# A change to a kernel

A Trainium2 kernel in Tile. Each change is traced through the code before it is run; then its result is given, and at the end why.

## The inputs

From the reference program:

~~~python
D_MODEL = 1024
BATCH = 1
SEQ = 256
DEPTH = 2
GRID_W = 64
CTX_LEN = 256
N_MIXERS = 3
NORM_EPS = 1e-6
ATTN_HEADS = 8
ATTN_KV_HEADS = 2
ATTN_HEAD_DIM = D_MODEL // ATTN_HEADS
ATTN_GROUP = ATTN_HEADS // ATTN_KV_HEADS
ROPE_THETA = 10000.0
Q_BLOCK = 128
S5_GROUP = 16
S5_GROUPS = D_MODEL // S5_GROUP
S5_STATE = 64
S5_CHUNK = 128
S5_DT_MIN = 1e-3
S5_DT_MAX = 1e-1
SSD_INNER = 2 * D_MODEL
SSD_HEAD_DIM = 64
SSD_HEADS = SSD_INNER // SSD_HEAD_DIM
SSD_GROUPS = 4
SSD_HEADS_PER_GROUP = SSD_HEADS // SSD_GROUPS
SSD_STATE = 128
SSD_CONV = 5
SSD_CHUNK = 128
SSD_CONV_CH = SSD_INNER + 2 * SSD_GROUPS * SSD_STATE
SSD_PROJ = SSD_INNER + SSD_CONV_CH + 2 * SSD_HEADS
SSD_DT_MIN = 1e-3
SSD_DT_MAX = 1e-1
MOE_GROUPS = 4
MOE_EXPERTS_PER_GROUP = 8
MOE_EXPERTS = MOE_GROUPS * MOE_EXPERTS_PER_GROUP
MOE_TOP_K = 2
MOE_HIDDEN = 256
kernel_name = 'hybrid_gqa_s5_ssd_hmoe_prefix_dit'
~~~

The reference program's inputs, by name, type and shape:

~~~text
x: float32 [1, 256, 1024]
c: float32 [1, 1024]
ctx: float32 [1, 256, 1024]
c_ctx: float32 [1024]
mod_w: float32 [2, 1024, 6144]
mod_b: float32 [2, 6144]
norm1_g: float32 [2, 1024]
norm2_g: float32 [2, 1024]
attn_w_qkv: float32 [1, 1024, 1536]
attn_q_gain: float32 [1, 128]
attn_k_gain: float32 [1, 128]
attn_w_o: float32 [1, 1024, 1024]
s5_a_re: float32 [1, 2, 64, 64]
s5_a_im: float32 [1, 2, 64, 64]
s5_log_dt: float32 [1, 2, 64]
s5_b_re: float32 [1, 2, 64, 64, 16]
s5_b_im: float32 [1, 2, 64, 64, 16]
s5_c_re: float32 [1, 2, 64, 16, 64]
s5_c_im: float32 [1, 2, 64, 16, 64]
s5_d: float32 [1, 1024]
s5_w_glu: float32 [1, 1024, 2048]
s5_b_glu: float32 [1, 2048]
ssd_w_in: float32 [0, 1024, 5184]
ssd_conv_w: float32 [0, 5, 3072]
ssd_conv_b: float32 [0, 3072]
ssd_dt_bias: float32 [0, 2, 32]
ssd_a_log: float32 [0, 2, 32]
ssd_d: float32 [0, 32]
ssd_norm_g: float32 [0, 2048]
ssd_w_out: float32 [0, 2048, 1024]
moe_w_group: float32 [2, 1024, 4]
moe_b_group: float32 [2, 4]
moe_w_router: float32 [2, 1024, 32]
moe_b_router: float32 [2, 32]
moe_w_gate: float32 [2, 32, 1024, 256]
moe_w_up: float32 [2, 32, 1024, 256]
moe_w_down: float32 [2, 32, 256, 1024]
~~~

## The kernel

This version passes the check below. Parts that the changes do not touch are left out, as marked.

~~~python
import math
from contextlib import ExitStack
import numpy as np
import concourse.bass as bass
import concourse.tile as tile
from concourse import mybir
F32 = mybir.dt.float32
BF = mybir.dt.bfloat16
I32 = mybir.dt.int32
AF = mybir.ActivationFunctionType
OP = mybir.AluOpType
AX = mybir.AxisListType
PSUM = bass.MemoryType.PSUM
DRAM = bass.MemoryType.DRAM
D = 1024
KT = 8
HD = 128
# ... lines 18 to 21 left out
class Core:
    def __init__(self, ctx, tc, a, ring_bufs):
        self.tc, self.nc, self.a, self.ctx = tc, tc.nc, a, ctx
        self.flip = 0
        nc = self.nc
        self.cp = ctx.enter_context(tc.tile_pool(name="const", bufs=1))
        self.ring = ctx.enter_context(tc.tile_pool(name="ring", bufs=ring_bufs))
        self.dp = ctx.enter_context(tc.tile_pool(name="dram", bufs=1, space=DRAM))
        cp = self.cp
        self.ident = cp.tile([128, 128], F32, name="ident")
        jp = cp.tile([128, 128], F32, name="jp")
        nc.gpsimd.iota(jp, pattern=[[1, 128]], base=0, channel_multiplier=-1,
                       allow_small_or_imprecise_dtypes=True)
        nc.vector.tensor_scalar(self.ident, jp, 0.0, None, op0=OP.is_equal)
        self.before = cp.tile([128, 128], BF, name="before")
        nc.vector.tensor_scalar(self.before, jp, 0.0, None, op0=OP.is_gt)
# ... lines 38 to 45 left out
    def fetch(self, src, n):
        t = self.ring.tile([128, SLOTF], F32, name="ring", tag="ring").rearrange("p (k n) -> p k n", k=n)
        self.nc.sync.dma_start(t, src)
        return t
    def evac(self, out, in_):
        self.flip ^= 1
        if self.flip:
            self.nc.vector.tensor_copy(out, in_)
        else:
            self.nc.scalar.activation(out, in_, AF.Copy)
class Mod:
    def __init__(self, core):
        self.core, self.psum = core, None
        nc, cp, a = core.nc, core.cp, core.a
        self.cT = cp.tile([128, KT, 32], F32, name="cT")
        nc.vector.memset(self.cT, 0.0)
        cc = cp.tile([128, 2, KT], F32, name="cc")
        nc.scalar.dma_start(cc[:, 0, :], a["c"].rearrange("o (p k) -> p (o k)", p=128))
        nc.scalar.dma_start(cc[:, 1, :], a["c_ctx"].rearrange("(p k) -> p k", p=128))
        nc.scalar.activation(self.cT[:, :, 0:2].rearrange("p k j -> p j k"), cc, AF.Silu)
        self.bank, self.tiles, self.sb = {}, {}, {}
        self.bias(0, 0)
    def load(self, i, ch):
        c = self.core
        for q in range(4):
            n = D * ch + 256 * q
            self.tiles[i, ch, q] = c.fetch(c.a["mod_w"][i].rearrange("(p k) n -> p k n", p=128)[:, :, n:n + 256], KT)
    def chunk(self, i, ch):
        c = self.core
        nc = c.nc
        b, half = ch // 2, ch % 2
        if half == 0:
            self.bank[i, b] = self.psum.tile([128, 512], F32, name="gv", tag="gv")
        for k in range(KT):
            for q in range(4):
                nc.tensor.matmul(self.bank[i, b][32 * q:32 * q + 32, 256 * half:256 * half + 256],
                                 self.cT[:, k, :], self.tiles[i, ch, q][:, k, :],
                                 start=(k == 0), stop=(k == KT - 1), skip_group_check=True)
        if half:
            mb = self.sb[i, b]
            nc.vector.tensor_add(mb, mb, self.bank[i, b])
            if b or i:
                for j in range(2):
                    dst = c.mv[i, j, 2048 * b:2048 * b + 2048].rearrange("(h q n) -> q h n", h=2, q=4)
                    nc.gpsimd.dma_start(dst, mb[j:j + 97:32, :].rearrange("q (h n) -> q h n", h=2))
            if (i, b) != (1, 2):
                self.bias(i + (b + 1) // 3, (b + 1) % 3)
    def bias(self, i, b):
# ... lines 94 to 101 left out
    def columns(self, i, g, name):
# ... lines 103 to 109 left out
        nc.vector.scalar_tensor_tensor(col[:, 1, :, 0:2], col[:, 1, :, 0:2], 1.0,
                                       gg[:, :, None].to_broadcast([128, KT, 2]), op0=OP.add, op1=OP.mult)
        return col
    def row(self, i, j, ch, out):
        c = self.core
        c.nc.gpsimd.dma_start(out, c.mv[i, j:j + 1, ch * D:ch * D + D].to_broadcast([128, D]))
def rstd(c, out, ss, n):
    nc = c.nc
    w = out.shape[1]
# ... lines 119 to 192 stand in the diff
                        nc.scalar.activation(uT[:, kk, s], p[:, s], AF.Identity, bias=col[:, 0, kk, j:j + 1],
                                             scale=col[:, 1, kk, j:j + 1])
                    else:
                        nc.vector.tensor_scalar(uT[:, kk, s], p[:, s], col[:, 1, kk, j:j + 1], col[:, 0, kk, j:j + 1],
# ... lines 197 to 203 stand in the diff
            i = 1 if b == 2 else 0
            acc = bank("acc")
# ... lines 206 to 220 stand in the diff
            else:
                s5 = sq.rearrange("p h (a s f) -> p h a s f", a=2, s=2)
                q5 = q.rearrange("p h (a s f) -> p h a s f", a=2, s=2)
                sn = tab[:, t - 2, 1, i, :].rearrange("p (a s f) -> p a s f", a=2, s=2)
                for w in range(2):
                    nc.vector.tensor_mul(s5[:, :, :, w, :], q5[:, :, :, 1 - w, :],
                                         sn[:, None, :, w, :].to_broadcast([128, n, 2, 32]))
                nc.vector.tensor_mul(q, q, tab[:, t - 2, 0, i:i + 1, :].to_broadcast([128, n, HD]))
                nc.vector.tensor_add(q, q, sq)
            rot[t, b] = q
        qT = {}
        def turn_k(t):
            p = bank("pt")
            for g in range(2):
# ... lines 235 to 241 stand in the diff
            c.evac(x, p.rearrange("p (h d) -> p h d", h=4))
            qT[t, g] = x
# ... lines 244 to 277 stand in the diff
        def out(t):
            j = 1 if t < 2 else 0
            acc = [bank("acc") for _ in range(2)]
            for h in range(8):
# ... lines 282 to 296 stand in the diff
                scores((n - 3) % 4, (n - 3) // 4)
# ... lines 298 to 317 stand in the diff
        self.c, self.layer, self.tiles_j, self.wk, self.ps = c, layer, tiles, wk, ps
        tiles = self.tiles = [n for n, _ in tiles]
        self.nt = nt = len(tiles)
        nc, a, i = c.nc, c.a, layer
        self.ts = c.dp.tile([128 * nt, D], F32, name=f"ts{i}")
        self.tab = c.dp.tile([ROUNDS * 2048, 1], I32, name=f"tab{i}")
        self.ys = c.dp.tile([2048, D], F32, name=f"ys{i}")
        self.wr = wk.tile([128, KT, 64], F32, name="wr")
# ... lines 326 to 331 left out
        fill = wk.tile([128, ROUNDS * 16], I32, name="fill")
# ... lines 333 to 335 left out
        self.st = wk.tile([128, 2], F32, name="st")
# ... lines 337 to 349 left out
        nc.gpsimd.iota(self.tok, pattern=[[128, nt]], base=0, channel_multiplier=1)
    def bank(self, tag, bufs):
        return self.ps.tile([128, 512], F32, name=tag, tag=tag, bufs=bufs)
# ... lines 353 to 364 left out
        c, nc, wk = self.c, self.c.nc, self.wk
        h = c.h[self.tiles[n]]
        shift, scale, _ = self.scale_rows(j)
        t = wk.tile([128, D], F32, name="t", tag="t4", bufs=4)
        nc.scalar.activation(t, h, AF.Square, accum_out=self.st[:, 0:1])
# ... lines 370 to 384 left out
        lg = wk.tile([128, 128], F32, name="lg", tag="lg")
# ... lines 386 to 390 left out
        c, nc, wk, nt = self.c, self.c.nc, self.wk, self.nt
        V = nc.vector
        def new(name, *shape, dt=F32):
            return wk.tile([128, *shape], dt, name=name)
# ... lines 395 to 409 left out
        V.tensor_reduce(gw, gx, axis=AX.X, op=OP.add)
# ... lines 411 to 415 left out
        V.tensor_reduce(em, el, axis=AX.X, op=OP.max)
        V.tensor_tensor(el, el, bc(em[:, :, None], nt, 8), op=OP.subtract)
        nc.scalar.activation(el, el, AF.Exp)
        V.tensor_reduce(esum, el, axis=AX.X, op=OP.add)
# ... lines 420 to 423 left out
        m2, o2 = first_max(el, self.pref8, 8, "b")
        self.w = w = new("w", 2, nt)
        den = new("den", nt)
        V.tensor_tensor(den, m1, m2, op=OP.add)
# ... lines 428 to 448 left out
        V.tensor_scalar(self.rounds, cnt, 63.0, None, op0=OP.add)
        V.tensor_scalar(self.rounds, self.rounds, 6, None, op0=OP.arith_shift_right)
# ... lines 451 to 461 left out
        inr, pi, rf = new("inr", 2, nt), new("pi", 2, nt, dt=I32), new("rf", 2, nt)
        V.tensor_scalar(inr, pe[:, 0], 64.0, None, op0=OP.is_lt)
        V.tensor_tensor(w, w, inr, op=OP.mult)
        V.tensor_copy(pi, pe[:, 0])
        V.tensor_scalar(pi, pi, 63, None, op0=OP.bitwise_and)
# ... lines 467 to 520 left out
    def weights(self, e, fetch=None):
        a, i = self.c.a, self.layer
        fetch = fetch or self.c.fetch
# ... lines 524 to 549 left out
    def overflow(self):
        c, nc, a, i, wk = self.c, self.c.nc, self.c.a, self.layer, self.wk
        V = nc.vector
        n = nc.values_load(self.rounds[0:1, 0:1], min_val=1, max_val=ROUNDS)
        with c.tc.For_i(1, n, 1) as r:
            with c.tc.For_i(0, NE, 1) as e:
# ... lines 556 to 567 left out
                for t, (n_, j) in enumerate(self.tiles_j):
                    sel = wk.tile([128, 128], F32, name="osel")
                    nc.gpsimd.iota(iota, pattern=[[1, 128]], base=128 * t, channel_multiplier=0,
                                   allow_small_or_imprecise_dtypes=True)
# ... lines 572 to 580 left out
    def combine(self, n, j):
        c, nc, wk = self.c, self.c.nc, self.wk
# ... lines 583 to 585 left out
        for k in range(2):
            t = wk.tile([128, D], F32, name="yg", tag="t4", bufs=4)
            nc.gpsimd.indirect_dma_start(
                out=t, out_offset=None, in_=self.ys,
                in_offset=bass.IndirectOffsetOnAxis(ap=self.yrow[:, k, n:n + 1], axis=0),
                bounds_check=2047, oob_is_err=False)
            y.append(t)
        nc.vector.tensor_scalar(y[0], y[0], self.w[:, 0, n:n + 1], None, op0=OP.mult)
        nc.vector.scalar_tensor_tensor(y[0], y[1], self.w[:, 1, n:n + 1], y[0], op0=OP.mult, op1=OP.add)
        nc.vector.tensor_mul(y[0], y[0], gate)
        nc.vector.tensor_add(h, h, y[0])
TWO_PI = 2.0 * math.pi
C1 = 6.28125
# ... lines 599 to 611 stand in the diff
        self.wd = dp.tile([n, 128, CH * 2 * 128], F32, name="s5w")
# ... lines 613 to 628 stand in the diff
            V.tensor_scalar(t, x, -87.0, None, op0=OP.is_gt)
            V.tensor_scalar(r, x, -87.0, 88.0, op0=OP.max, op1=OP.min)
            V.tensor_scalar(n, r, 1.0 / math.log(2.0), MAGIC, op0=OP.mult, op1=OP.add)
            V.tensor_scalar(n, n, MAGIC, None, op0=OP.subtract)
            for k in (LN2_HI, math.log(2.0) - LN2_HI):
                V.scalar_tensor_tensor(r, n, -k, r, op0=OP.mult, op1=OP.add)
            q = new("q")
            V.tensor_scalar(q, r, 1.0 / 40320.0, None, op0=OP.mult)
            for k in (5040.0, 720.0, 120.0, 24.0, 6.0, 2.0, 1.0):
                V.scalar_tensor_tensor(q, q, 1.0 / k, r, op0=OP.add, op1=OP.mult)
            V.tensor_scalar(n.bitcast(I32), n, 127.0, 8388608.0, op0=OP.add, op1=OP.mult)
            V.tensor_mul(n, n, t)
            if less1 is not None:
                V.tensor_mul(r, q, n)
                V.scalar_tensor_tensor(less1, n, -1.0, r, op0=OP.add, op1=OP.add)
            V.scalar_tensor_tensor(out, q, 1.0, n, op0=OP.add, op1=OP.mult)
# ... lines 645 to 661 stand in the diff
        V.tensor_scalar(cs, cm1, 1.0, None, op0=OP.add)
# ... lines 663 to 676 stand in the diff
        V.tensor_mul(coef[1], ab[1], are)
        V.tensor_mul(t, nr, aim)
# ... lines 679 to 685 stand in the diff
            V.tensor_copy(pw[i][:, 1], ab[i])
# ... lines 687 to 798 stand in the diff
        self.us = c.dp.tile([512, D], F32, name="s5u")
    def bank(self, tag, bufs):
        return self.ps.tile([128, 512], F32, name=tag, tag=tag, bufs=bufs)
    def t4(self, name):
        return self.wk.tile([128, D], F32, name=name, tag="t4", bufs=7)
    def inputs(self):
        c, nc, wk = self.c, self.c.nc, self.wk
        g = self.t4("g1")
# ... lines 807 to 814 left out
        st = wk.tile([128, 4, 2], F32, name="st")
        for t in range(4):
            shift, scale = rows[1 if t < 2 else 0]
# ... lines 818 to 829 left out
        blocks = self.us.rearrange("(b j) d -> b j d", j=8)
# ... lines 831 to 834 left out
    def load(self, n):
        c, nc, par = self.c, self.c.nc, self.par
        v = c.fetch(par.vd[n].rearrange("p (g n) -> p g n", g=CH), CH).rearrange("p g (i n) -> p g i n", i=2)
        w = c.fetch(par.wd[n].rearrange("p (g n) -> p g n", g=CH), CH).rearrange("p g (i n) -> p g i n", i=2)
        if n % 2 == 0:
            self.T = c.ring.tile([128, SLOTF], F32, name="ring", tag="ring").rearrange("p (g n) -> p g n", g=16)
            for j in range(8):
                o = 16 * (7 - j)
                nc.sync.dma_start(self.T[16 * j:16 * j + 16], par.kd[:, CH * n:CH * n + 16, o:o + 128])
        er = self.wk.tile([128, 3 * CH * 64], F32, name="er", tag="er", bufs=2)
        nc.sync.dma_start(er, par.ed[n])
        return v, w, self.T[:, CH * (n % 2):CH * (n % 2) + CH], er
    def first(self, n, L):
        c, nc, wk = self.c, self.c.nc, self.wk
        V, G = nc.vector, nc.gpsimd
        v, w, T, er = L
# ... lines 851 to 863 left out
        vp = [self.bank("v", 4) for _ in range(2)]
# ... lines 865 to 869 left out
        cs, sn = er[:, 0:512], er[:, 512:1024]
        t = [wk.tile([128, 512], F32, name=f"t{i}", tag=f"t{i}", bufs=2) for i in range(4)]
        V.tensor_tensor(t[0], vp[0], cs, op=OP.mult)
        V.tensor_tensor(t[1], vp[1], sn, op=OP.mult)
        G.tensor_tensor(t[0], t[0], t[1], op=OP.add)
        V.tensor_tensor(t[2], vp[1], cs, op=OP.mult)
        V.tensor_tensor(t[3], vp[0], sn, op=OP.mult)
        G.tensor_tensor(t[2], t[2], t[3], op=OP.subtract)
        rho = wk.tile([128, CH, 64], F32, name="rho", tag="rho", bufs=2)
# ... lines 879 to 887 left out
        R = [er[:, 1024 + 256 * i:1280 + 256 * i].rearrange("p (g k) -> p g k", g=CH) for i in range(2)]
# ... lines 889 to 910 left out
    def run(self):
        c, nc, wk = self.c, self.c.nc, self.wk
# ... lines 913 to 917 left out
        L, S = {}, {}
# ... lines 919 to 942 left out
        bias = [self.t4("bg") for _ in range(2)]
        for k in range(2):
            nc.gpsimd.dma_start(bias[k], c.a["s5_b_glu"][0:1, D * k:D * k + D].to_broadcast([128, D]))
        m2 = self.t4("m2")
        c.mod.row(1, 0, 2, m2)
        for cb in range(2):
            s = slice(512 * cb, 512 * cb + 512)
            for m in range(2):
# ... lines 951 to 958 left out
                for k in range(2):
                    nc.vector.tensor_add(t[k], o[k], bias[k][:, s])
                nc.scalar.activation(t[1], t[1], AF.Sigmoid)
                nc.vector.tensor_mul(t[0], t[0], t[1])
                nc.vector.tensor_mul(t[0], t[0], m2[:, s])
                h = c.h[2 + m][:, s]
                nc.vector.tensor_add(h, h, t[0])
# ... lines 966 to 990 stand in the diff
            for t in range(4):
                nc.sync.dma_start(a["h2"][128 * t:128 * t + 128], c.h[t])
            return
        with tc.tile_pool(name="s5", bufs=1) as wk, tc.tile_pool(name="s5_ps", bufs=1, space=PSUM) as ps:
            S5(c, par, wk, ps).run()
# ... lines 996 to 999 left out
        with tc.tile_pool(name="moe1", bufs=1) as wk, tc.tile_pool(name="moe1_ps", bufs=1, space=PSUM) as ps:
# ... lines 1001 to 1008 left out
    for n, (_, j) in enumerate(tiles):
# ... lines 1010 to 1013 left out
    for n, (_, j) in enumerate(tiles):
# ... lines 1015 to 1027 left out
    tab = np.stack([np.cos(ang), np.sin(ang) * sign]).astype(np.float32)
    tab = tab.reshape(2, 32, 8, HD).transpose(0, 2, 1, 3).reshape(2, 2, 128, HD)
    arrays["rope"] = np.ascontiguousarray(np.broadcast_to(tab.transpose(2, 1, 0, 3)[:, :, :, None], (128, 2, 2, 2, HD)))
    lane = lambda x: x[0].transpose(0, 2, 1).reshape(128, NG)
# ... lines 1032 to 1035 left out
    cm = [inputs[n][0].transpose(0, 3, 1, 2).reshape(128, NG, 16) for n in ("s5_c_re", "s5_c_im")]
# ... lines 1037 to 1051 left out
~~~

## The check

Each version is built for the chip and then run in the instruction-level simulator with its race detector on. The run must end, and the outputs must be finite and agree with the reference within bounds. A version can fail by a data race, a semaphore race, a deadlock, NaN or inf, wrong values, a read of memory that it has not written, or a refusal by the build. The simulator fills memory that was never written with NaN and refuses most reads of bytes that still belong to an earlier tile. Tile gives a tile its slot at its first write; tiles of one tag take their slots in the order in which the code first writes them, while other ready work may be reordered; a deadlock over slots is found when the kernel is built.

## Change 1, to the kernel above

~~~diff
--- before.py
+++ after.py
@@ -119,74 +119,93 @@
     v = c.small.tile([128, 16], F32, name="rs", tag="rs", bufs=3)[:, 0:w]
     nc.vector.tensor_scalar(v, ss, 1.0 / n, EPS, op0=OP.mult, op1=OP.add)
     nc.gpsimd.tensor_tensor(out, v, c.mhalf[:, 0:w], op=OP.pow)
-def attention(c, mod):
+class Steps:
+    def __init__(self, *gens):
+        self.gens = list(gens)
+    @property
+    def done(self):
+        return not self.gens
+    def __call__(self, n=1):
+        for _ in range(n):
+            while self.gens:
+                try:
+                    next(self.gens[0])
+                    break
+                except StopIteration:
+                    self.gens.pop(0)
+    def finish(self):
+        while not self.done:
+            self()
+def attention(c, mod, par):
     nc, tc, a = c.nc, c.tc, c.a
     with ExitStack() as ctx:
         wk = ctx.enter_context(tc.tile_pool(name="att", bufs=1))
+        pk = ctx.enter_context(tc.tile_pool(name="s5par", bufs=1, side="right"))
         ps = ctx.enter_context(tc.tile_pool(name="att_ps", bufs=1, space=PSUM))
+        early = ExitStack()
+        ek = early.enter_context(tc.tile_pool(name="early", bufs=1, side="right"))
         mod.psum = ps
-        BUFS = {"acc": 2, "sc": 3, "pt": 2}
+        BUFS = {"acc": 2, "sc": 2, "pt": 2, "kp": 1}
         def bank(tag):
             return ps.tile([128, 512], F32, name=tag, tag=tag, bufs=BUFS[tag])
-        def t4(name="t4"):
-            return wk.tile([128, D], F32, name=name, tag="t4", bufs=5)
-        mod.load(0, 0)
         lat = a["x"][0].rearrange("(b i) d -> i b d", i=8)
         for t in range(2):
             nc.sync.dma_start(c.h[t], a["ctx"][0, 128 * t:128 * t + 128])
         for t in range(2):
             for i in range(4):
                 nc.sync.dma_start(c.h[2 + t][32 * i:32 * i + 32], lat[4 * t + i])
-        mod.load(0, 1)
+        for ch in range(2):
+            mod.load(0, ch)
         w = a["attn_w_qkv"][0].rearrange("(p k) n -> p k n", p=128)
         wq = {}
         for n in (2, 0, 1):
             wq[n] = [c.fetch(w[:, 4 * s:4 * s + 4, 512 * n:512 * n + 512], 4) for s in range(2)]
-        for ch in range(2, 4):
+        for ch in range(2, 6):
             mod.load(0, ch)
         w = a["attn_w_o"][0].rearrange("(h p) n -> p h n", p=128)
         wo = [c.fetch(w[:, 2 * s:2 * s + 2], 2) for s in range(4)]
-        for ch in range(4, 6):
-            mod.load(0, ch)
         for ch in range(6):
             mod.load(1, ch)
-        c.prefetch()
-        tab = wk.tile([128, 2, 2, 2, HD], F32, name="tab")
+        par.setup(pk, ek)
+        bg = Steps(par.phases(), par.work(lambda: bank("pt"), lambda: bank("kp")))
         gb = wk.tile([128, 2, HD], F32, name="gb")
         gs = wk.tile([128, 2, HD], F32, name="gs")
+        tab = wk.tile([128, 2, 2, 2, HD], F32, name="tab")
         for i, n in enumerate(("attn_q_gain", "attn_k_gain")):
             nc.scalar.dma_start(gb[:, i, :], a[n].to_broadcast([128, HD]))
         nc.scalar.dma_start(tab, a["rope"])
+        st = wk.tile([128, 4, 4], F32, name="st")
+        hn = wk.tile([128, KT, 512], F32, name="hn", tag="oT").rearrange("p (t k) n -> p t (k n)", t=4)
+        hr = []
+        for t in range(4):
+            x = hn[:, t]
+            nc.scalar.activation(x, c.h[t], AF.Square, accum_out=st[:, t, 0:1])
+            rstd(c, st[:, t, 1:2], st[:, t, 0:1], D)
+            nc.vector.tensor_scalar(x, c.h[t], st[:, t, 1:2], None, op0=OP.mult)
+            hr.append(x)
         nc.vector.tensor_scalar(gb[:, 0, :], gb[:, 0, :], HD ** -0.5, None, op0=OP.mult)
         g5 = gb.rearrange("p q (a s f) -> p (q a) s f", a=2, s=2)
         o5 = gs.rearrange("p q (a s f) -> p (q a) s f", a=2, s=2)
         for s in range(2):
             nc.vector.tensor_copy(o5[:, :, s, :], g5[:, :, 1 - s, :])
         for ti in range(2):
-            nc.vector.tensor_mul(tab[:, ti, 0], tab[:, ti, 0], gb)
-            nc.vector.tensor_mul(tab[:, ti, 1], tab[:, ti, 1], gs)
-        uT = wk.tile([128, KT, 512], F32, name="uT", tag="uo", bufs=2)
-        st = wk.tile([128, 4, 4], F32, name="st")
-        hr = []
-        for t in range(4):
-            x = t4("hr")
-            nc.scalar.activation(x, c.h[t], AF.Square, accum_out=st[:, t, 0:1])
-            rstd(c, st[:, t, 1:2], st[:, t, 0:1], D)
-            nc.vector.tensor_scalar(x, c.h[t], st[:, t, 1:2], None, op0=OP.mult)
-            hr.append(x)
+            nc.gpsimd.tensor_mul(tab[:, ti, 0], tab[:, ti, 0], gb)
+            nc.gpsimd.tensor_mul(tab[:, ti, 1], tab[:, ti, 1], gs)
+        bg(8)
         mod.chunk(0, 0)
+        uT = wk.tile([128, KT, 512], F32, name="uT", tag="uT")
         raw = []
         for k in range(KT):
-            if k == 6:
+            if k == 7:
                 mod.chunk(0, 1)
                 col = mod.columns(0, a["norm1_g"][0], "col0")
-            p = bank(("acc", "sc", "pt", "sc", "acc", "pt", "sc", "acc")[k])
+            p = bank(("acc", "sc", "pt", "sc", "acc", "pt", "kp", "acc")[k])
             raw.append(p)
             for t in range(4):
                 nc.tensor.transpose(p[:, 128 * t:128 * t + 128], hr[t][:, k::KT], c.ident)
-            if k < 6:
+            if k < 7:
                 continue
-            for kk in (range(7) if k == 6 else (7,)):
+            for kk in range(8):
                 p = raw[kk]
                 for j, s in ((1, slice(0, 256)), (0, slice(256, 512))):
                     if j:
@@ -197,7 +216,7 @@
                                                 op0=OP.mult, op1=OP.add)
         kT = wk.tile([128, 2, 512], F32, name="kT")
         vv = wk.tile([128, 4, 256], F32, name="vv")
-        oT = wk.tile([128, KT, 512], F32, name="oT", tag="uo", bufs=2)
+        oT = wk.tile([128, KT, 512], F32, name="oT", tag="oT")
         rot = {}
         def project(t, b):
             n = 2 if b == 2 else 4
@@ -206,15 +225,16 @@
             for k in range(KT):
                 nc.tensor.matmul(acc, uT[:, k, 128 * t:128 * t + 128], wq[b][k // 4][:, k % 4, :],
                                  start=(k == 0), stop=(k == KT - 1))
-            q = wk.tile([128, 4, HD], F32, name="qk", tag="qk", bufs=4)[:, 0:n]
+            q = wk.tile([128, 4, HD], F32, name="qk", tag="qk", bufs=3)[:, 0:n]
             sq = wk.tile([128, 4, HD], F32, name="sq", tag="sq", bufs=2)[:, 0:n]
             nr = wk.tile([128, 4], F32, name="nr", tag="nr", bufs=2)[:, 0:n]
+            nc.scalar.activation(sq.rearrange("p h d -> p (h d)"), acc[:, 0:128 * n], AF.Square)
             nc.scalar.activation(q.rearrange("p h d -> p (h d)"), acc[:, 0:128 * n], AF.Copy)
+            nc.vector.tensor_reduce(nr, sq, axis=AX.X, op=OP.add)
+            rstd(c, nr, nr, HD)
             if b == 2:
                 nc.vector.tensor_copy(vv[:, t, :], acc[:, 256:512])
-            nc.scalar.activation(sq.rearrange("p h d -> p (h d)"), acc[:, 0:128 * n], AF.Square)
-            nc.vector.tensor_reduce(nr, sq, axis=AX.X, op=OP.add)
-            rstd(c, nr, nr, HD)
+            bg(1)
             nc.vector.tensor_mul(q, q, nr[:, :, None].to_broadcast([128, n, HD]))
             if t < 2:
                 nc.vector.tensor_mul(q, q, gb[:, i:i + 1, :].to_broadcast([128, n, HD]))
@@ -235,7 +255,7 @@
                 nc.tensor.transpose(p[:, 128 * g:128 * g + 128], rot[t, 2][:, g, :], c.ident)
             c.evac(kT[:, :, 128 * t:128 * t + 128], p[:, 0:256].rearrange("p (h d) -> p h d", h=2))
         def turn_q(t, g):
-            x = wk.tile([128, 4, HD], F32, name="qT", tag="qT", bufs=3)
+            x = lk.tile([128, 4, HD], F32, name="qT", tag="qT", bufs=3)
             p = bank("pt")
             for h in range(4):
                 nc.tensor.transpose(p[:, 128 * h:128 * h + 128], rot[t, g][:, h, :], c.ident)
@@ -244,34 +264,41 @@
         P = {}
         def scores(t, g):
             nk = 256 if t < 2 else 512
-            mx = wk.tile([128, 4, 3], F32, name="mx", tag="mx", bufs=3)
+            mx = lk.tile([128, 4, 3], F32, name="mx", tag="mx", bufs=3)
             for h in range(4):
                 s = bank("sc")
                 nc.tensor.matmul(s[:, 0:nk], qT[t, g][:, h, :], kT[:, g, 0:nk], start=True, stop=True)
                 if h % 2 == 0:
-                    pr2 = t4("pr")
+                    pr2 = lk.tile([128, D], F32, name="pr", tag="pr", bufs=4)
                 pr = pr2[:, 512 * (h % 2):512 * (h % 2) + 512]
                 nc.vector.tensor_reduce(mx[:, h, 0:1], s[:, 0:nk], axis=AX.X, op=OP.max, negate=True)
                 nc.scalar.activation(pr[:, 0:nk], s[:, 0:nk], AF.Exp, bias=mx[:, h, 0:1], accum_out=mx[:, h, 1:2])
-                nc.vector.reciprocal(mx[:, h, 2:3], mx[:, h, 1:2])
+                P[t, g, h] = pr
+                bg(1)
+            nc.vector.reciprocal(mx[:, :, 2], mx[:, :, 1])
+            for h in range(4):
+                pr = P[t, g, h]
                 nc.vector.tensor_scalar(pr[:, 0:nk], pr[:, 0:nk], mx[:, h, 2:3], None, op0=OP.mult)
-                P[t, g, h] = pr
         def values(t, g):
             nk = 2 if t < 2 else 4
             pts = []
-            for kt in range(nk):
-                p = bank("pt")
-                for h in range(4):
-                    nc.tensor.transpose(p[:, 128 * h:128 * h + 128], P[t, g, h][:, 128 * kt:128 * kt + 128], c.ident)
-                x = wk.tile([128, 512], F32, name="pT", tag="pT", bufs=4)
-                c.evac(x, p)
-                pts.append(x)
-            o = bank("acc")
-            for kt in range(nk):
-                nc.tensor.matmul(o, vv[:, kt, 128 * g:128 * g + 128], pts[kt], start=(kt == 0), stop=(kt == nk - 1))
+            for kt in range(nk + 1):
+                if kt < nk:
+                    p = bank("pt")
+                    for h in range(4):
+                        nc.tensor.transpose(p[:, 128 * h:128 * h + 128], P[t, g, h][:, 128 * kt:128 * kt + 128], c.ident)
+                    x = lk.tile([128, 512], F32, name="pT", tag="pT", bufs=3)
+                    c.evac(x, p)
+                    pts.append(x)
+                if kt == 1:
+                    bg(1)
+                    o = bank("acc")
+                if kt:
+                    k = kt - 1
+                    nc.tensor.matmul(o, vv[:, k, 128 * g:128 * g + 128], pts[k], start=(k == 0), stop=(k == nk - 1))
             c.evac(oT[:, 4 * g:4 * g + 4, 128 * t:128 * t + 128], o.rearrange("p (h q) -> p h q", h=4))
         def rows():
-            m2 = wk.tile([128, 2, D], F32, name="m2", tag="uo", bufs=2)
+            m2 = wk.tile([128, KT, 512], F32, name="m2", tag="uT").rearrange("p (j q) n -> p j (q n)", j=4)
             for j in range(2):
                 mod.row(0, j, 2, m2[:, j, :])
             return m2
@@ -282,15 +309,25 @@
                 for n in range(2):
                     nc.tensor.matmul(acc[n], oT[:, h, 128 * t:128 * t + 128], wo[h // 2][:, h % 2, 512 * n:512 * n + 512],
                                      start=(h == 0), stop=(h == 7))
-            y = t4("y")
+                if h % 2:
+                    bg(1)
+            y = m2[:, 2 + t % 2]
             for n in range(2):
                 s = slice(512 * n, 512 * n + 512)
                 nc.vector.tensor_mul(y[:, s], acc[n], m2[:, j, s])
             nc.gpsimd.tensor_add(c.h[t], c.h[t], y)
         for t in range(4):
             project(t, 2)
-        fill = {8: [lambda: mod.chunk(0, 2)], 9: [lambda: mod.chunk(0, 3), lambda: out(0)],
-                10: [lambda: out(1)], 11: [lambda: mod.chunk(0, 4), lambda: out(2)]}
+            if t:
+                turn_k(t - 1)
+            bg(2)
+        while len(bg.gens) > 1:
+            bg(1)
+        early.close()
+        lk = ctx.enter_context(tc.tile_pool(name="late", bufs=1, side="right", reuse_waits="tile"))
+        fill = {4: [lambda: mod.chunk(0, 2)], 6: [lambda: mod.chunk(0, 3)],
+                8: [lambda: mod.chunk(0, 4)], 9: [lambda: mod.chunk(0, 5), lambda: out(0)],
+                10: [lambda: out(1)], 11: [lambda: out(2)]}
         m2 = None
         for n in range(12):
             if 0 <= n - 3 < 8:
@@ -298,20 +335,21 @@
             if n < 8:
                 project(n % 4, n // 4)
             if n == 0:
-                for t in range(4):
-                    turn_k(t)
+                turn_k(3)
             for f in fill.get(n, []):
                 f()
                 if n == 9 and m2 is None:
                     m2 = rows()
             if 0 <= n - 2 < 8:
                 turn_q((n - 2) % 4, (n - 2) // 4)
+            bg(2)
             if 0 <= n - 4 < 8:
                 values((n - 4) % 4, (n - 4) // 4)
-        mod.chunk(0, 5)
+            bg(1)
         out(3)
         for ch in range(6):
             mod.chunk(1, ch)
+        bg.finish()
 ROUNDS = 8
 class Moe:
     def __init__(self, c, layer, tiles, wk, ps):
@@ -599,13 +637,14 @@
 C2 = float(np.float32(TWO_PI - C1))
 C3 = TWO_PI - C1 - C2
 PI_LO = 3.1415925
+HALF_LO = 0.49999997
 MAGIC = 12582912.0
 LN2_HI = 0.693359375
 NG = 64
 CH = 8
 class S5Params:
-    def __init__(self, c, wk, ps):
-        self.c, self.wk, self.ps = c, wk, ps
+    def __init__(self, c):
+        self.c = c
         dp = c.dp
         n = NG // CH
         self.vd = dp.tile([n, 128, CH * 2 * 128], F32, name="s5v")
@@ -613,16 +652,15 @@
         self.ed = dp.tile([n, 128, 3 * CH * 64], F32, name="s5e")
         self.kd = dp.tile([16, NG, 240], F32, name="s5k")
         self.rho8 = c.cp.tile([128, NG], F32, name="rho8")
-    def bank(self, tag, bufs):
-        return self.ps.tile([128, 512], F32, name=tag, tag=tag, bufs=bufs)
-    def setup(self):
-        c, nc, wk = self.c, self.c.nc, self.wk
+        self.lane = c.small.tile([128, 3, NG], F32, name="lane")
+        c.nc.scalar.dma_start(self.lane, c.a["s5_lane"])
+    def setup(self, wk, tmp):
+        self.wk, self.tmp = wk, tmp
+        c, nc = self.c, self.c.nc
         V, A = nc.vector, nc.scalar
-        p = wk.tile([128, 3, NG], F32, name="lane")
-        A.dma_start(p, c.a["s5_lane"])
-        are, aim, dt = p[:, 0], p[:, 1], p[:, 2]
-        def new(name):
-            return wk.tile([128, NG], F32, name=name, tag=name)
+        are, aim, dt = (self.lane[:, i] for i in range(3))
+        def new(name, pool=tmp):
+            return pool.tile([128, NG], F32, name=name, tag=name)
         x, r, n, t = new("x"), new("r"), new("n"), new("t")
         rho, sn, cs, em = new("rho"), new("sn"), new("cs"), new("em")
         def exp(x, out, less1=None):
@@ -645,17 +683,29 @@
         exp(dt, dt)
         V.tensor_mul(x, are, dt)
         exp(x, rho, em)
-        V.tensor_mul(self.rho8, rho, rho)
-        for _ in range(2):
-            V.tensor_mul(self.rho8, self.rho8, self.rho8)
         V.tensor_mul(r, aim, dt)
         V.tensor_scalar(n, r, 1.0 / TWO_PI, MAGIC, op0=OP.mult, op1=OP.add)
         V.tensor_scalar(n, n, MAGIC, None, op0=OP.subtract)
         for k in (C1, C2, C3):
             V.scalar_tensor_tensor(r, n, -k, r, op0=OP.mult, op1=OP.add)
+        self.t8 = t8 = [new("t8h"), new("t8l")]
+        V.tensor_scalar(t8[0], r, 8.0 / TWO_PI, MAGIC / 4096, op0=OP.mult, op1=OP.add)
+        V.tensor_scalar(t8[0], t8[0], MAGIC / 4096, None, op0=OP.subtract)
+        V.tensor_copy(t8[1], r)
+        for k in (C1, C2, C3):
+            V.scalar_tensor_tensor(t8[1], t8[0], -k / 8, t8[1], op0=OP.mult, op1=OP.add)
+        V.tensor_scalar(t8[1], t8[1], 8.0 / TWO_PI, None, op0=OP.mult)
         V.tensor_scalar(r, r, PI_LO, -PI_LO, op0=OP.min, op1=OP.max)
         A.activation(sn, r, AF.Sin)
         A.activation(cs, r, AF.Sin, scale=0.5)
+        V.tensor_mul(self.rho8, rho, rho)
+        for _ in range(2):
+            V.tensor_mul(self.rho8, self.rho8, self.rho8)
+        den = new("den")
+        V.tensor_mul(den, are, are)
+        V.tensor_mul(t, aim, aim)
+        V.tensor_add(den, den, t)
+        V.reciprocal(den, den)
         V.tensor_mul(cs, cs, cs)
         cm1 = new("cm1")
         V.tensor_scalar(cm1, cs, -2.0, None, op0=OP.mult)
@@ -663,14 +713,10 @@
         self.ab = ab = [new("abr"), new("abi")]
         V.tensor_mul(ab[0], rho, cs)
         V.tensor_mul(ab[1], rho, sn)
-        nr, den = new("nr"), new("den")
+        nr = new("nr")
         V.tensor_mul(nr, em, cs)
         V.tensor_add(nr, nr, cm1)
-        V.tensor_mul(den, are, are)
-        V.tensor_mul(t, aim, aim)
-        V.tensor_add(den, den, t)
-        V.reciprocal(den, den)
-        self.coef = coef = [new("cfr"), new("cfi")]
+        self.coef = coef = [new("cfr", wk), new("cfi", wk)]
         V.tensor_mul(coef[0], nr, are)
         V.tensor_mul(t, ab[1], aim)
         V.tensor_add(coef[0], coef[0], t)
@@ -679,7 +725,7 @@
         V.tensor_sub(coef[1], coef[1], t)
         for x in coef:
             V.tensor_mul(x, x, den)
-        pw = [wk.tile([128, 8, NG], F32, name=f"pw{i}") for i in range(2)]
+        pw = [tmp.tile([128, 8, NG], F32, name=f"pw{i}") for i in range(2)]
         V.memset(pw[0][:, 0], 1.0)
         V.memset(pw[1][:, 0], 0.0)
         for i in range(2):
@@ -687,112 +733,175 @@
         for lo, n in ((1, 1), (2, 2), (3, 4)):
             s, d = slice(1, 1 + n), slice(lo + 1, lo + 1 + n)
             b = [pw[i][:, lo:lo + 1].to_broadcast([128, n, NG]) for i in range(2)]
-            self.cmul(V, [pw[i][:, d] for i in range(2)], [pw[i][:, s] for i in range(2)], b, (n, NG))
-        self.P = P = [wk.tile([128, NG, 8], F32, name=f"P{i}") for i in range(2)]
+            y = [tmp.tile([128, 4, NG], F32, name=f"py{i}", tag=f"py{i}")[:, 0:n] for i in range(4)]
+            for k, (p, q) in enumerate(((0, 0), (1, 1), (0, 1), (1, 0))):
+                V.tensor_mul(y[k], pw[p][:, s], b[q])
+            V.tensor_sub(pw[0][:, d], y[0], y[1])
+            V.tensor_add(pw[1][:, d], y[2], y[3])
+        self.P = P = [wk.tile([128, NG, 8], F32, name=f"P{i}") for i in range(3)]
         for i in range(2):
             x = pw[i].rearrange("p m g -> p g m")
             V.tensor_copy(P[i][0:64], x[0:64])
             V.tensor_copy(P[i][64:128], x[64:128, :, ::-1])
-        self.e8 = e = [new("e8r"), new("e8i")]
-        V.tensor_copy(e[0], cs)
-        V.tensor_copy(e[1], sn)
-        for _ in range(3):
-            self.cmul(V, e, e, e, (NG,))
+        V.tensor_add(P[2], P[0], P[1])
         dm = self.dm = wk.tile([128, NG // 2, 16], F32, name="dm")
-        V.memset(dm, 0.0)
+        nc.gpsimd.memset(dm, 0.0)
         for q in range(2):
             src = c.a["s5_d"][0].rearrange("(g q c) -> q g c", q=2, c=16)[q:q + 1]
             A.dma_start(dm[64 * q:64 * q + 16], src.to_broadcast([16, NG // 2, 16]))
         V.tensor_mul(dm, dm, c.sel36[:, None, 0:16].to_broadcast([128, NG // 2, 16]))
         self.bd = [wk.tile([128, CH, 64], F32, name=f"bd{i}") for i in range(2)]
         for x in self.bd:
-            V.memset(x, 0.0)
-    def cmul(self, eng, out, x, y, shape, key="cm"):
-        n = int(np.prod(shape))
-        t = [self.wk.tile([128, 512], F32, name=f"{key}{i}", tag=f"{key}{i}") for i in range(4)]
-        v = []
-        for z in t:
-            z = z[:, 0:n]
-            if len(shape) == 2:
-                z = z.rearrange("p (a b) -> p a b", a=shape[0])
-            elif len(shape) == 3:
-                z = z.rearrange("p (a b c) -> p a b c", a=shape[0], b=shape[1])
-            v.append(z)
-        eng.tensor_tensor(v[0], x[0], y[0], op=OP.mult)
-        eng.tensor_tensor(v[1], x[1], y[1], op=OP.mult)
-        eng.tensor_tensor(v[2], x[0], y[1], op=OP.mult)
-        eng.tensor_tensor(v[3], x[1], y[0], op=OP.mult)
-        eng.tensor_tensor(out[0], v[0], v[1], op=OP.subtract)
-        eng.tensor_tensor(out[1], v[2], v[3], op=OP.add)
-    def phases(self, n):
+            nc.gpsimd.memset(x, 0.0)
+        self.kk = tmp.tile([128, 64], F32, name="kk")
+        nc.gpsimd.iota(self.kk, pattern=[[1, 64]], base=0, channel_multiplier=0, allow_small_or_imprecise_dtypes=True)
+        self.quarter = wk.tile([128, 1], F32, name="quarter")
+        nc.gpsimd.memset(self.quarter, math.pi / 2)
+    def phases(self):
+        c, nc, tmp = self.c, self.c.nc, self.tmp
+        V, A, G = nc.vector, nc.scalar, nc.gpsimd
+        m = CH // 2
+        for u in range(NG // m):
+            g = slice(m * u, m * u + m)
+            n, half = u // 2, u % 2
+            if half == 0:
+                e = tmp.tile([128, 3 * CH * 64], F32, name="er", tag="er", bufs=1)
+                E = [e[:, i * CH * 64:(i + 1) * CH * 64].rearrange("p (g k) -> p g k", g=CH) for i in range(2)]
+                o = 2 * CH * 64
+                R = [e[:, o + i * CH * 32:o + (i + 1) * CH * 32].rearrange("p (g k) -> p g k", g=CH) for i in range(2)]
+            h = slice(m * half, m * half + m)
+            x, y, z = (tmp.tile([128, m, 64], F32, name=f"ph{i}", tag=f"ph{i}", bufs=2) for i in range(3))
+            kk = self.kk[:, None, :].to_broadcast([128, m, 64])
+            t8 = [self.t8[i][:, g, None].to_broadcast([128, m, 64]) for i in range(2)]
+            V.tensor_tensor(x, kk, t8[0], op=OP.mult)
+            V.tensor_tensor(z, kk, t8[1], op=OP.mult)
+            V.tensor_scalar(y, x, MAGIC, MAGIC, op0=OP.add, op1=OP.subtract)
+            V.tensor_tensor(x, x, y, op=OP.subtract)
+            V.tensor_tensor(x, x, z, op=OP.add)
+            V.tensor_scalar(x, x, HALF_LO, -HALF_LO, op0=OP.min, op1=OP.max)
+            V.scalar_tensor_tensor(y, x, -1.0, x, op0=OP.mult, op1=OP.min)
+            A.activation(E[1][:, h], x, AF.Sin, scale=TWO_PI)
+            A.activation(E[0][:, h], y, AF.Sin, scale=TWO_PI, bias=self.quarter)
+            yield
+            if half:
+                g = slice(CH * n, CH * n + CH)
+                b = [self.ab[i][:, g, None].to_broadcast([128, CH, 32]) for i in range(2)]
+                x = [E[i][:, :, 31:63] for i in range(2)]
+                y = [tmp.tile([128, CH, 32], F32, name=f"py{i}", tag=f"py{i}") for i in range(2)]
+                G.tensor_tensor(R[0], x[0], b[0], op=OP.mult)
+                G.tensor_tensor(y[0], x[1], b[1], op=OP.mult)
+                G.tensor_tensor(R[0], R[0], y[0], op=OP.subtract)
+                yield
+                G.tensor_tensor(R[1], x[0], b[1], op=OP.mult)
+                G.tensor_tensor(y[1], x[1], b[0], op=OP.mult)
+                G.tensor_tensor(R[1], R[1], y[1], op=OP.add)
+                G.dma_start(self.ed[n], e)
+                yield
+    def operands(self, n):
         c, nc, wk = self.c, self.c.nc, self.wk
-        V = nc.gpsimd
+        V = nc.vector
         g = slice(CH * n, CH * n + CH)
-        t = wk.tile([128, 3 * CH * 64], F32, name="er", tag="er", bufs=1)
-        E = [t[:, i * CH * 64:(i + 1) * CH * 64].rearrange("p (g k) -> p g k", g=CH) for i in range(2)]
-        R = [t[:, 2 * CH * 64 + i * CH * 32:2 * CH * 64 + (i + 1) * CH * 32].rearrange("p (g k) -> p g k", g=CH)
-             for i in range(2)]
-        V.memset(E[0][:, :, 0:1], 1.0)
-        V.memset(E[1][:, :, 0:1], 0.0)
+        bc = self.bc.pop(n)
+        sh = [128, CH, 16]
+        cf = [self.coef[i][:, g, None].to_broadcast(sh) for i in range(2)]
+        s = wk.tile([128, 6, CH, 16], F32, name="ops", tag="ops", bufs=2)
+        y = [wk.tile(sh, F32, name=f"bt{i}", tag=f"bt{i}") for i in range(2)]
+        V.tensor_tensor(s[:, 0], bc[:, 0], cf[0], op=OP.mult)
+        V.tensor_tensor(y[0], bc[:, 1], cf[1], op=OP.mult)
+        V.tensor_tensor(s[:, 1], bc[:, 0], cf[1], op=OP.mult)
+        V.tensor_tensor(y[1], bc[:, 1], cf[0], op=OP.mult)
+        V.tensor_tensor(s[:, 4], bc[:, 2], bc[:, 3], op=OP.subtract)
+        V.tensor_tensor(s[:, 5], bc[:, 2], bc[:, 3], op=OP.add)
+        V.tensor_tensor(s[:, 0], s[:, 0], y[0], op=OP.subtract)
+        V.tensor_tensor(s[:, 1], s[:, 1], y[1], op=OP.add)
+        V.tensor_tensor(s[:, 2], s[:, 1], s[:, 0], op=OP.subtract)
+        V.tensor_tensor(s[:, 3], s[:, 0], s[:, 1], op=OP.add)
+        return bc, s
+    def blocks(self, s):
+        V = self.c.nc.vector
         for i in range(2):
-            V.tensor_copy(E[i][:, :, 1:2], self.e8[i][:, g, None])
-        for lo, m in ((1, 1), (2, 2), (4, 4), (8, 8), (16, 16), (32, 31)):
-            b = [E[i][:, :, lo:lo + 1].to_broadcast([128, CH, m]) for i in range(2)]
-            self.cmul(V, [E[i][:, :, lo + 1:lo + 1 + m] for i in range(2)],
-                      [E[i][:, :, 1:1 + m] for i in range(2)], b, (CH, m), "pm")
-        b = [self.ab[i][:, g, None].to_broadcast([128, CH, 32]) for i in range(2)]
-        self.cmul(V, R, [E[i][:, :, 31:63] for i in range(2)], b, (CH, 32), "pm")
-        nc.scalar.dma_start(self.ed[n], t)
-    def chunk(self, n):
+            V.tensor_copy(self.bd[i][0:64, :, 0:16], s[0:64, i])
+            V.tensor_copy(self.bd[i][64:128, :, 32:48], s[64:128, i])
+    def fetch(self, n):
+        bc = self.wk.tile([128, 4, CH, 16], F32, name="bc", tag="bc", bufs=2)
+        self.c.nc.gpsimd.dma_start(bc, self.c.a["s5_bc"][:, :, CH * n:CH * n + CH])
+        self.bc[n] = bc
+    def work(self, bank, kbank):
         c, nc, wk = self.c, self.c.nc, self.wk
-        V, G = nc.vector, nc.gpsimd
-        kp = self.bank("kp", 1)
-        kv = kp.rearrange("p (g n) -> p g n", g=CH // 2)
-        for half in range(2):
-            g0 = CH * n + 4 * half
-            g = slice(g0, g0 + 4)
-            bc = wk.tile([128, 4, 4, 16], F32, name="bc", tag="bc", bufs=2)
-            nc.scalar.dma_start(bc, c.a["s5_bc"][:, :, g])
-            bb = [wk.tile([128, 4, 16], F32, name=f"bb{i}", tag=f"bb{i}", bufs=2) for i in range(2)]
-            cf = [self.coef[i][:, g, None].to_broadcast([128, 4, 16]) for i in range(2)]
-            self.cmul(V, bb, [bc[:, 0], bc[:, 1]], cf, (4, 16))
-            for i in range(2):
-                d = self.bd[i][:, 4 * half:4 * half + 4]
-                V.tensor_copy(d[0:64, :, 0:16], bb[i][0:64])
-                V.tensor_copy(d[64:128, :, 32:48], bb[i][64:128])
-            sh = [128, 4, 8, 16]
-            vl = [wk.tile([128, 4, 8, 16], F32, name=f"vl{i}", tag=f"vl{i}", bufs=1) for i in range(2)]
-            self.cmul(V, vl, [self.P[i][:, g, ::-1][:, :, :, None].to_broadcast(sh) for i in range(2)],
-                      [bb[i][:, :, None, :].to_broadcast(sh) for i in range(2)], (4, 8, 16))
-            w = wk.tile([128, 4, 2, 128], F32, name="w", tag="w", bufs=2)
-            wv = [w[:, :, i, :].rearrange("p g (i c) -> p g i c", i=8) for i in range(2)]
-            self.cmul(G, wv, [self.P[i][:, g, :, None].to_broadcast(sh) for i in range(2)],
-                      [bc[:, 2 + i][:, :, None, :].to_broadcast(sh) for i in range(2)], (4, 8, 16), "pm")
-            G.tensor_scalar(w[:, :, 1, :], w[:, :, 1, :], -1.0, None, op0=OP.mult)
-            vt = wk.tile([128, 4, 2, 128], F32, name="vt", tag="vt", bufs=2)
-            for i in range(2):
-                p = self.bank("vp", 2)
-                for k in range(4):
-                    nc.tensor.transpose(p[:, 128 * k:128 * k + 128], vl[i][:, k].rearrange("p j c -> p (j c)"), c.ident)
-                nc.scalar.activation(vt[:, :, i, :], p.rearrange("p (g n) -> p g n", g=4), AF.Copy)
-            s = slice(1024 * half, 1024 * half + 1024)
-            nc.sync.dma_start(self.vd[n][:, s], vt.rearrange("p g i n -> p (g i n)"))
-            nc.sync.dma_start(self.wd[n][:, s], w.rearrange("p g i n -> p (g i n)"))
-            for k in range(4):
+        V, G, A = nc.vector, nc.gpsimd, nc.scalar
+        per = CH // 2
+        sh = [128, 2, 8, 16]
+        self.bc = {}
+        self.fetch(0)
+        yield
+        last = None
+        for u in range(NG // 2 + 1):
+            n = u // per
+            if u % per == 0 and u < NG // 2:
+                bc, s = self.operands(n)
+                if n + 1 < NG // CH:
+                    self.fetch(n + 1)
+                yield
+            if u < NG // 2:
+                g, lg = slice(2 * u, 2 * u + 2), slice(2 * (u % per), 2 * (u % per) + 2)
+                P = [x[:, g, ::-1][:, :, :, None].to_broadcast(sh) for x in self.P]
+                B = [s[:, i, lg][:, :, None, :].to_broadcast(sh) for i in (0, 2, 3)]
+                vl = wk.tile([128, 2, 2, 128], F32, name="vl", tag="vl", bufs=2)
+                v = [vl[:, i].rearrange("p g (i c) -> p g i c", i=8) for i in range(2)]
+                vt1 = wk.tile(sh, F32, name="v1", tag="v1")
+                V.tensor_tensor(vt1, B[0], P[2], op=OP.mult)
+                V.tensor_tensor(v[0], B[2], P[1], op=OP.mult)
+                V.tensor_tensor(v[1], B[1], P[0], op=OP.mult)
+                P = [x[:, g, :, None].to_broadcast(sh) for x in self.P]
+                C = [x[:, None, :].to_broadcast(sh) if 0 else x[:, :, None, :].to_broadcast(sh)
+                     for x in (bc[:, 2, lg], s[:, 4, lg], s[:, 5, lg])]
+                w = wk.tile([128, 2, 2, 128], F32, name="w", tag="w", bufs=2)
+                wv = [w[:, :, i].rearrange("p g (i c) -> p g i c", i=8) for i in range(2)]
+                wt1 = wk.tile(sh, F32, name="w1", tag="w1")
+                G.tensor_tensor(wt1, C[0], P[2], op=OP.mult)
+                G.tensor_tensor(wv[0], C[2], P[1], op=OP.mult)
+                G.tensor_tensor(wv[1], C[1], P[0], op=OP.mult)
+                yield
+                V.tensor_tensor(v[0], vt1, v[0], op=OP.subtract)
+                V.tensor_tensor(v[1], vt1, v[1], op=OP.add)
+                G.tensor_tensor(wv[0], wt1, wv[0], op=OP.subtract)
+                G.tensor_tensor(wv[1], wv[1], wt1, op=OP.subtract)
+            yield
+            if last is not None:
+                n1, k1, vl1, w1 = last
+                p = bank()
                 for i in range(2):
-                    q = k % 2
-                    nc.tensor.matmul(kv[64 * q:64 * q + 64, 2 * half + k // 2, :], self.bd[i][:, 4 * half + k, :],
-                                     w[:, k, i, :], start=(i == 0), stop=(i == 1), skip_group_check=True)
-        ks = wk.tile([128, CH // 2, 128], F32, name="ks", tag="ks", bufs=2)
-        V.tensor_copy(ks, kv)
-        for q in range(2):
-            f, b = 64 * q, 64 * q + 32
-            gq = slice(CH // 2 * n, CH // 2 * n + CH // 2)
-            V.tensor_tensor(ks[f:f + 16, :, 0:16], kv[b:b + 16, :, 112:128], ks[f:f + 16, :, 0:16], op=OP.add)
-            V.tensor_add(ks[f:f + 16, :, 0:16], ks[f:f + 16, :, 0:16], self.dm[f:f + 16, gq])
-            dst = self.kd.rearrange("c (g q) n -> c q g n", q=2)[:, q, gq]
-            nc.sync.dma_start(dst[:, :, 112:240], ks[f:f + 16])
-            nc.sync.dma_start(dst[:, :, 0:112], ks[b:b + 16, :, 0:112])
+                    for k in range(2):
+                        nc.tensor.transpose(p[:, 256 * k + 128 * i:256 * k + 128 * i + 128], vl1[:, i, k], c.ident)
+                vt = wk.tile([128, 512], F32, name="vt", tag="vt", bufs=2)
+                A.activation(vt, p, AF.Copy)
+                o = slice(512 * k1, 512 * k1 + 512)
+                A.dma_start(self.vd[n1][:, o], vt)
+                A.dma_start(self.wd[n1][:, o], w1.rearrange("p g i n -> p (g i n)"))
+                yield
+                if k1 == 0:
+                    kp = kbank()
+                    kv = kp.rearrange("p (g n) -> p g n", g=per)
+                    self.blocks(s1)
+                for q in range(2):
+                    for i in range(2):
+                        nc.tensor.matmul(kv[64 * q:64 * q + 64, k1], self.bd[i][:, 2 * k1 + q, :], w1[:, q, i, :],
+                                         start=(i == 0), stop=(i == 1), skip_group_check=True)
+                if k1 == per - 1:
+                    yield
+                    ks = wk.tile([128, per, 128], F32, name="ks", tag="ks")
+                    V.tensor_copy(ks, kv)
+                    gq = slice(per * n1, per * n1 + per)
+                    for q in range(2):
+                        f, b = 64 * q, 64 * q + 32
+                        V.tensor_tensor(ks[f:f + 16, :, 0:16], kv[b:b + 16, :, 112:128], ks[f:f + 16, :, 0:16], op=OP.add)
+                        V.tensor_add(ks[f:f + 16, :, 0:16], ks[f:f + 16, :, 0:16], self.dm[f:f + 16, gq])
+                        dst = self.kd.rearrange("c (g q) n -> c q g n", q=2)[:, q, gq]
+                        A.dma_start(dst[:, :, 112:240], ks[f:f + 16])
+                        A.dma_start(dst[:, :, 0:112], ks[b:b + 16, :, 0:112])
+                yield
+            if u < NG // 2:
+                last, s1 = (n, u % per, vl, w), s
 class S5:
     def __init__(self, c, par, wk, ps):
         self.c, self.par, self.wk, self.ps = c, par, wk, ps
@@ -966,25 +1075,19 @@
 def build(tc, a, dbg=()):
     with ExitStack() as ctx:
         ctx.enter_context(tc.manual_schedule())
-        c = Core(ctx, tc, a, 8)
+        c = Core(ctx, tc, a, 7)
         hp = ctx.enter_context(tc.tile_pool(name="h", bufs=1))
         c.small = ctx.enter_context(tc.tile_pool(name="small", bufs=2))
         nc = tc.nc
         c.h = [hp.tile([128, D], F32, name=f"h{t}") for t in range(4)]
         W = {}
-        c.prefetch = lambda: None
         c.mod = mod = Mod(c)
-        attention(c, mod)
+        par = S5Params(c)
+        attention(c, mod, par)
         if "h1" in dbg:
             for t in range(4):
                 nc.sync.dma_start(a["h1"][128 * t:128 * t + 128], c.h[t])
             return
-        with tc.tile_pool(name="s5par", bufs=1) as wk, tc.tile_pool(name="s5par_ps", bufs=1, space=PSUM) as ps:
-            par = S5Params(c, wk, ps)
-            par.setup()
-            for n in range(NG // CH):
-                par.phases(n)
-                par.chunk(n)
         with tc.tile_pool(name="moe", bufs=1) as wk, tc.tile_pool(name="moe_ps", bufs=1, space=PSUM) as ps:
             moe(c, 0, ((0, 1), (1, 1), (2, 0), (3, 0)), wk, ps)
         if "h2" in dbg:
~~~

### Trace

1. The hunks, in order.
- Head: class `Steps`. `attention` takes `par` and opens `pk` and `ek` on the right side. PSUM is `{"acc": 2, "sc": 2, "pt": 2, "kp": 1}`.
- Loads: chunks 2 to 5 are fetched before `wo`, and the ring goes from 8 to 7.
- Start: `hn` in tag `oT`, `tab` products on GpSimd, `bg(8)`, and raw banks evacuated only at k == 7.
- `project`: `qk` bufs 3, reordered Square and Copy, `bg(1)`.
- `turn_q`, `scores`, `values`: tiles move to `lk`, one reciprocal, pipelined `values`.
- `out` and main loop: `m2` in tag `uT`, `y` in its rows 2 and 3, a new `fill`, `early.close()`, `bg.finish()`.
- `S5Params`: `t8`, phases by Sin, `P[2]`, three-product complex multiply, `work` generator.
- `build`: `S5Params(c)` before attention, and the separate S5 parameter stage removed.

2. PSUM count. acc 2 + sc 2 + pt 2 + kp 1 + `gv` 1 = 8 banks of 2 KiB. It was 2+3+2+1 = 8. The chip has 8 per partition (the Trainium skill, PSUM), so it fits exactly.

3. Raw banks. k = 0..7 take acc, sc, pt, sc, acc, pt, kp, acc. At k = 7 the third `acc` is first written by a transpose while `raw[0]` is unread; its reader `p = raw[kk]` is traced afterwards. Is that a slot deadlock? The evacuation of kk = 0 needs `col` and `raw[0]`, not `raw[7]`, and it runs on ScalarE or VectorE. `mod.chunk(0, 1)` and `columns` precede the k = 7 transposes. So kk = 0 can run, free the slot and let PE go on. The original kernel already needs such overtaking: fetch 9 of an 8-slot ring is traced before any reader of fetch 1, and it must wait for a matmul traced later. The cycle does not close. The body of `columns` is left out; whether it takes a bank is not visible.

4. Ring with 7 slots. Indices: 0-7 chunks 0 and 1; 8-9 `wq[2]`; 10-11 `wq[0]`; 12-13 `wq[1]`; 14-29 chunks 2-5; 30-33 `wo`; then layer 1. Chunk 0 reads 0-3, and fetch 7 waits for it, before chunk 1. At n = 4, `wq[1]` plus 14-17 is six live. At n = 6, `wq[1]` plus 18-21 is six, slots coming from the free pool. At n = 9 `chunk(0, 5)` is first in the list and uses 26-29, then `out(0)` uses four `wo` slots. `out(3)` releases those four before `chunk(1, 0)`, and the other three slots can prefetch. No position needs more than seven.

5. `qk` with 3 slots. `project(0,2)`, `project(1,2)`, `turn_k(0)`, `project(2,2)`, `turn_k(1)`, and so on: two live. At n = 0 `rot[3,2]` and `rot[0,0]` live, then `turn_k(3)`. At n = 2 three live and `turn_q(0,0)` frees one, before `project(3,0)` at n = 3. Exactly three suffice. `pr` has four halves-pairs: `scores` of this n takes two while the previous two await `values`, giving four. `pT`: matmul k follows evacuation k+1, so two live of three.

6. `values` boundaries. For nk = 2, kt = 0, 1, 2: `o` is taken at kt == 1, matmuls k = 0 (start) and 1 (stop). For nk = 4 the last trip is kt = 4, k = 3. Each `pts[k]` is filled before use. `mx[:, :, 1]` is written by four `accum_out`s before the joint reciprocal.

7. Tags `oT` and `uT`. `hn` is [128,8,512] viewed as four rows of 1024; its last readers are the k = 7 transposes, and `oT` is first written at n = 4. `m2` replaces `uT` at n = 9, after `project` at n = 7. Rows 0-1 come from `mod.row` on `mv` of chunks 2-3 (n = 4, 6); rows 2-3 are written by `tensor_mul` before `tensor_add`. Nothing unwritten is read.

8. Does anything use `ek` after `early.close()`? Its tiles are `t8`, `ab`, `kk`, `er`, `ph*`, `py*` and setup temporaries. The loop `while len(bg.gens) > 1` runs until `phases` raises StopIteration. `work` uses `coef`, `P`, `bd`, `dm`, `ops`, `bc`, all in `wk` = `pk`. `coef` is made with `new("cfr", wk)`. No use remains.

9. Phase arithmetic. r lies within ±π, so 8r/2π is within ±4; adding 3072 rounds to 2^-12. kk·t8h is at most 252 in units of 2^-12, under 2^24, exact. `y` is the rounded value, x − y + z is clamped to ±0.49999997, and the cosine argument π/2 − 2π|x| lies in ±π/2. E[0][0] = 1 and E[1][0] = 0, as the old memsets. `R` covers E[31:63], 32 columns, times `ab`, as before. `quarter` is memset before it is read.

10. Products. v0 = b0(P0+P1) − (b0+b1)P1 = b0P0 − b1P1; v1 = b0(P0+P1) + (b1−b0)P0 = b0P1 + b1P0. w0 = c0P0 − c1P1; w1 = (c0−c1)P0 − c0(P0+P1) = −(c1P0 + c0P1). The old signs hold.

11. `work` pipeline. u = 0: `last` is None; `last, s1` are set. u = 1: k1 = 0, `blocks(s1)` on chunk 0. u = 4: `operands(1)` makes a new `s`, while the last unit k1 = 3 of chunk 0 still uses `bd` of chunk 0. u = 5: `blocks` for chunk 1 follows those matmuls. u = 32: only the tail, n1 = 7, k1 = 3, then `ks` goes out. `vl` and `w` of u−1 are read while u's exist: two slots. Offsets 512·k1 reach 2048, the row width. Bank columns 256k + 128i match (g i n).

12. Is `kv` legal? Each pair i = 0, 1 closes before the next starts. A start clears only bits, not data (the Trainium skill, PSUM), so finished columns survive. The `ks` add has one PSUM input and one SBUF input. The GpSimd compute operands in `work` and `phases` are all SBUF.

13. Background banks: each `pt` is evacuated in its own step; `kp` spans chunks but only `work` takes it after `raw[6]`. `bg` inside `out` touches neither `acc` nor `gv`.

14. Space, bytes per partition: ring 57344, att 57472, pk 40480, late 28864, h 16384, sum 200544; visible const and small about 4256, giving 204800 of about 212,800. About 8 KiB remains for `mod.sb`, `sel36`, the columns and other tiles whose lines are left out. The early pool is smaller than late. The sum cannot be finished; nothing printed exceeds the limit.

15. Weighing: every traced count closes, several exactly. The riskiest new access is the third `acc` at k = 7, closed by evacuations that do not depend on it. Residual risk is SBUF space and the unseen body of `columns`. The forecast is a pass.

Verdict before the run: it passes the check (chance of passing: 69 in 100).

### Result

The version passed the check.

## Why change 1 passed

A near version deadlocked:

~~~text
DeadlockException: Deadlock detected!
Tile ring_178 (needed by I-179, InstDMACopy from kernel.py::48) is waiting for a slot of tag 'ring' (without tag= or offset=, a tile's tag is its name) of pool 'ring' (bufs=7); all of that tag's slots are held by ring_164, ring_166, ring_168, ring_170, ring_172, ring_174, ring_176.
If the tiles on a line above must be live at the same time, raise bufs= for their tag or give some of them another tag.
  line 1152, in kernel: with tile.TileContext(nc) as tc:
~~~

From that version to this one:

~~~diff
--- before.py
+++ after.py
@@ -161,9 +161,8 @@
         for n in (2, 0, 1):
             wq[n] = [c.fetch(w[:, 4 * s:4 * s + 4, 512 * n:512 * n + 512], 4) for s in range(2)]
-        mod.load(0, 2)
+        for ch in range(2, 6):
+            mod.load(0, ch)
         w = a["attn_w_o"][0].rearrange("(h p) n -> p h n", p=128)
         wo = [c.fetch(w[:, 2 * s:2 * s + 2], 2) for s in range(4)]
-        for ch in range(3, 6):
-            mod.load(0, ch)
         for ch in range(6):
             mod.load(1, ch)
@@ -327,6 +326,7 @@
         early.close()
         lk = ctx.enter_context(tc.tile_pool(name="late", bufs=1, side="right", reuse_waits="tile"))
-        fill = {8: [lambda: mod.chunk(0, 2)], 9: [lambda: mod.chunk(0, 3), lambda: out(0)],
-                10: [lambda: out(1)], 11: [lambda: mod.chunk(0, 4), lambda: out(2)]}
+        fill = {4: [lambda: mod.chunk(0, 2)], 6: [lambda: mod.chunk(0, 3)],
+                8: [lambda: mod.chunk(0, 4)], 9: [lambda: mod.chunk(0, 5), lambda: out(0)],
+                10: [lambda: out(1)], 11: [lambda: out(2)]}
         m2 = None
         for n in range(12):
@@ -347,5 +347,4 @@
                 values((n - 4) % 4, (n - 4) // 4)
             bg(1)
-        mod.chunk(0, 5)
         out(3)
         for ch in range(6):
~~~

The place most easily broken is the ring, now `Core(ctx, tc, a, 7)`. The four `wo` tiles stay held until `out(3)`, and a `mod.chunk` needs four more at once, because its `for q in range(4)` loop sits inside `for k`. Together that is eight.

The message gives the near version's limit: `(bufs=7)`, all seven slots held, `ring_178` waiting. That version fetched `wo` after chunk 2 and before chunks 3 to 5. With the first fetch counted as 0, `wo` is 18-21 and chunk 3 is 22-25. Seven slots hold 18-24, and fetch 25 waits. The seven ids from `ring_164` to `ring_176` likely are those tiles; the message does not name them. At n = 9 `mod.chunk(0, 3)` stood before `out(0)`, so no `wo` slot could be freed before chunk 3 had its fourth tile.

Here `for ch in range(2, 6)` loads chunks 2 to 5 before `wo`, which becomes 30-33. The new `fill` consumes them at n = 4, 6, 8 and 9, with `mod.chunk(0, 5)` ahead of `lambda: out(0)`. Chunk 5 frees its four slots before `out(0)`, and no layer 0 chunk runs while all of `wo` is held. The earlier passing kernel had chunk 4 beside `wo`, exactly its eight slots. The rule comes from the message and the code.

On a chip. No chip run of this version is shown, and a pass in the simulator leaves that open.

The trace in hindsight. The forecast was right. Step 4 decided it: it counts the live ring tiles at n = 4, 6 and 9, puts `mod.chunk(0, 5)` before `out(0)`, and closes the same slot cycle that stopped the near version.

Step 14 is slightly off: "about 4256" for the visible const and small tiles. `ident`, `jp`, `before`, `cT`, `cc`, `rho8`, two slots of `lane` and three of `rs` give 512 + 512 + 256 + 1024 + 64 + 256 + 1536 + 192 = 4352, so the sum is 204896 and about 7,900 bytes remain. Step 13 is loose in "`kp` spans chunks": `kp = kbank()` runs at each `k1 == 0`, so one `kp` tile spans the four units of a single chunk and is read into `ks` before the next is taken.

Step 14's open sum and step 3's unseen body of `columns` rested on left-out lines; the pass settles both. Step 15 named the third `acc` as the riskiest access; the near run shows that the ring order was a real one.

To carry over. When a shared ring loses a slot or its loads are reordered, list the fetches in code order and count, at each consumer, the tiles still held plus all those it needs at once. Where the ring's slots cannot hold both, weights held across several later steps should be fetched after the groups consumed before their first use, with no group consumed while all of them are held, or `bufs` raised or some of them given another tag.
